# A change to a kernel

A Trainium2 kernel in raw Bass for eight cores. Each change is traced through the code before it is run; then its result is given, and at the end why.

## The inputs

From the reference program:

~~~python
D_MODEL = 1024
BATCH = 8
SEQ = 2048
DEPTH = 1
DEC_BATCH = 128
DEC_SEQ = 1
PAST_LEN = 16384
MIX = D_MODEL
POOL_WIDTH = MIX // 2
POOL_WINDOWS = (2, 4, 8, 16)
POOL_GROUPS = len(POOL_WINDOWS)
POOL_GROUP_W = POOL_WIDTH // POOL_GROUPS
POOL_HIST = max(POOL_WINDOWS) - 1
CONV_CH = MIX - POOL_WIDTH
CONV_K = 31
CONV_HIST = CONV_K - 1
IN_COLS = POOL_WIDTH + 2 * CONV_CH
N_MEM = 256
MEM_HEADS = 4
MEM_HEAD_DIM = D_MODEL // MEM_HEADS
D_FF = -(-8 * D_MODEL // (3 * 256)) * 256
EPS = 1e-6
def setup_inputs(seed: int = 0) -> dict:
    key = jax.random.key(seed)
    ks = jax.random.split(key, 32)
    f32 = jnp.float32
    def nrm(k, shape, scale=1.0):
        return jax.random.normal(k, shape, f32) * scale
    def gain(k, shape):
        return 1.0 + 0.05 * jax.random.normal(k, shape, f32)
    return {
        "x_prompt": nrm(ks[0], (BATCH, SEQ, D_MODEL)),
        "x_sample": nrm(ks[1], (DEC_BATCH, DEC_SEQ, D_MODEL)),
        "mem_prompt": nrm(ks[2], (BATCH, N_MEM, D_MODEL)),
        "state_pool": nrm(ks[3], (DEPTH, DEC_BATCH, POOL_HIST, POOL_WIDTH)),
        "state_conv": nrm(ks[4], (DEPTH, DEC_BATCH, CONV_HIST, CONV_CH), 0.5),
        "cache_mem_k": nrm(ks[5], (DEPTH, DEC_BATCH, N_MEM, MEM_HEADS, MEM_HEAD_DIM)),
        "cache_mem_v": nrm(ks[6], (DEPTH, DEC_BATCH, N_MEM, MEM_HEADS, MEM_HEAD_DIM)),
        "g_mix": gain(ks[7], (DEPTH, D_MODEL)),
        "w_in": nrm(ks[8], (DEPTH, D_MODEL, IN_COLS), D_MODEL ** -0.5),
        "pool_map_w": nrm(ks[9], (DEPTH, POOL_GROUPS, POOL_GROUP_W, POOL_GROUP_W), POOL_GROUP_W ** -0.5),
        "pool_map_b": nrm(ks[10], (DEPTH, POOL_WIDTH), 0.02),
        "pool_scale": gain(ks[11], (DEPTH, POOL_WIDTH)),
        "conv_dw_w": nrm(ks[12], (DEPTH, CONV_K, CONV_CH), CONV_K ** -0.5),
        "conv_dw_b": nrm(ks[13], (DEPTH, CONV_CH), 0.02),
        "conv_ln_g": gain(ks[14], (DEPTH, CONV_CH)),
        "conv_ln_b": nrm(ks[15], (DEPTH, CONV_CH), 0.02),
        "w_out": nrm(ks[16], (DEPTH, MIX, D_MODEL), MIX ** -0.5),
        "g_attn": gain(ks[17], (DEPTH, D_MODEL)),
        "g_mem": gain(ks[18], (DEPTH, D_MODEL)),
        "w_q": nrm(ks[19], (DEPTH, D_MODEL, D_MODEL), D_MODEL ** -0.5),
        "w_k": nrm(ks[20], (DEPTH, D_MODEL, D_MODEL), D_MODEL ** -0.5),
        "w_v": nrm(ks[21], (DEPTH, D_MODEL, D_MODEL), D_MODEL ** -0.5),
        "w_o": nrm(ks[22], (DEPTH, D_MODEL, D_MODEL), D_MODEL ** -0.5),
        "g_ffn": gain(ks[23], (DEPTH, D_MODEL)),
        "w_gate": nrm(ks[24], (DEPTH, D_MODEL, D_FF), D_MODEL ** -0.5),
        "w_up": nrm(ks[25], (DEPTH, D_MODEL, D_FF), D_MODEL ** -0.5),
        "w_down": nrm(ks[26], (DEPTH, D_FF, D_MODEL), D_FF ** -0.5),
        "g_final": gain(ks[27], (D_MODEL,)),
    }
~~~

## The kernel

This version passes the check below. Parts that the changes do not touch are left out, as marked.

~~~python
from contextlib import ExitStack
import numpy as np
import concourse.bass as bass
import concourse.mybir as mybir
from concourse.bass_utils import run_bass_kernel_spmd
F32 = mybir.dt.float32
BF16 = mybir.dt.bfloat16
AF = mybir.ActivationFunctionType
ALU = mybir.AluOpType
AX = mybir.AxisListType
D = 1024
SEQ = 2048
NS = 16
NMEM = 256
DFF = 2816
EPS = 1e-6
POOL_W = (2, 4, 8, 16)
CONV_K = 31
NCORES = 8
NT = NS + SEQ
TILES = ((0, 264), (264, 264), (528, 512), (1040, 512), (1552, 512))
QT = ((0, 1), (2,), (3,), (4,))
Q_OF = (0, 0, 1, 2, 3)
PROMPT = ((16, 248, 0), (0, 264, 248), (0, 512, 0), (0, 512, 0), (0, 512, 0))
ATT = (528, 1040, 1552, 16)
NU = 16
FFN_TILES = (2, 3, 4, 1, 0)
BLOCKS = ((0, 6), (6, 6), (12, 5), (17, 5))
NBK = len(BLOCKS)
C_GMIX, C_GATT, C_GFFN, C_GMEM, C_GFIN = 0, 8, 16, 24, 32
C_PB, C_PS, C_CB, C_LG, C_LB = 40, 44, 48, 52, 56
C_EPS, C_L16 = 60, 61
C_MASK = 64
C_IC = 96
C_WS = 160
C_CW = 288
C_CS = 416
NCON = 420
CONV_ORDER = np.arange(128).reshape(32, 4).T.ravel()
STAGE = {e: s for s, es in {
    "sample_sums": ("win_sp", "win_s", "ect", "ect_sum", "cy_s"),
    "softmax_stats": ("mx", "nb", "rc", "mx_s", "nb_s", "rc_s"),
    "norm_rstd": ("lnv", "rstd", "tln", "trs", "s_ln", "s_rstd"),
    "ln_steps": ("ln_mean", "ln_msq", "ln_var", "ln_sub"),
# ... lines 45 to 50 left out
class Signals:
    def __init__(self, nc, es):
        self.nc, self.es = nc, es
        self.sem, self.count, self.value, self.counting = {}, {}, {}, True
    def build(self):
        self.count, self.counting = {}, False
    def up(self, name, *key, by=1):
        stage = STAGE.get(name, name)
        if stage not in self.sem:
            self.sem[stage] = self.es.enter_context(self.nc.semaphore(stage))
        self.count[stage] = self.count.get(stage, 0) + by
        self.value[(name,) + key] = self.sem[stage], self.count[stage]
        return self.sem[stage], by
    def dma(self, name, *key):
        return self.up(name, *key, by=16)
    def at(self, *key):
        return (None, 1) if self.counting else self.value[key]
    def last(self, name):
        return self.sem[name], self.count[name]
class Counting:
    def __getattr__(self, name):
        return lambda *a, **k: self
class Banks:
    def __init__(self):
        self.next, self.freed_by, self.of = 0, {}, {}
    def take(self, freed_by, skip=(), tag=None):
        while self.next in skip:
            self.next = (self.next + 1) % 8
        b = self.next
        self.next = (b + 1) % 8
        old = self.freed_by.get(b)
        self.freed_by[b] = freed_by
        self.of[tag or freed_by] = b
        return b, old
def hcol(t):
    return 16 if t == 4 else TILES[t][0]
def norm_cols(key):
    if key[0] == "mem":
        return 0, NMEM
    if key[0] == "n2":
        return ATT[key[1]], 512
    return TILES[key[1]]
NORMS = ([("n1", 0), ("n1", 1), ("n1", 2), ("n1", 3), ("mem", 0), ("n1", 4)] + [("n2", a) for a in range(4)]
         + [("n3", t) for t in FFN_TILES] + [("n4", t) for t in FFN_TILES])
NORM_BEFORE = {k: NORMS[i - 1] for i, k in enumerate(NORMS) if i}
FFN_STEPS = [(bk, t, j) for bk in range(NBK) for t in FFN_TILES for j in range(BLOCKS[bk][1])]
TILE_STEPS = [(bk, t) for bk in range(NBK) for t in FFN_TILES]
GATES = [(0, 0), (0, 1), (1, 0), (1, 1), (0, 2), (1, 2), (0, 3), (1, 3)] + [(t, j) for t in (2, 3, 4) for j in range(4)]
WIN_AT = (0, 0, 1, 1)
def adder(key):
    if key in (("n1", 0), ("n1", 1)):
        return "sums"
    return "addg" if key == ("mem", 0) or key == ("n3", 2) or key[0] == "n2" and key[1] else "addv"
def late(t):
    return t <= 2
def acc_of(key):
    return 1 if key == ("n4", 0) else 2 if key[0] == "mem" else 0
def acc_before(key):
    before = [k for k in NORMS[:NORMS.index(key)] if acc_of(k) == acc_of(key) and adder(k) != "sums"]
    return before[-1] if before else None
def p_slot(n):
    return n % 2 if n < 4 else (2, 0, 1)[(n - 4) % 3]
P_BEFORE = {n: max([i for i in range(n) if p_slot(i) == p_slot(n)], default=None) for n in range(NU)}
def build_program():
    nc = bass.Bass("TRN2", target_bir_lowering=False)
    def din(name, shape):
        return nc.dram_tensor(name, list(shape), F32, kind="ExternalInput").ap()
    def dout(name, shape):
        return nc.dram_tensor(name, list(shape), F32, kind="ExternalOutput").ap()
    x_d = din("x", [128, 8, NT])
    mem_d = din("mem", [128, 8, NMEM])
    sp_d = din("sp", [128, 4, 15, NS])
    sc_d = din("sc", [128, 4, 30, NS])
    ck_d = din("ck", [NS, 128, 8, NMEM])
    cv_d = din("cv", [NS, 128, 2, D])
    w_in_d = din("w_in", [128, 12, 8, 128])
    wmap_d = din("wmap", [128, 4, 128])
    w_out_d = din("w_out", [128, 8, 8, 128])
    w_q_d = din("w_q", [128, 8, D])
    w_qt_d = din("w_qt", [128, 8, D])
    w_k_d = din("w_k", [128, 8, 8, 128])
    w_v_d = din("w_v", [128, 8, D])
    w_o_d = din("w_o", [128, 8, D])
    w_f_d = din("w_ffn", [22, 128, 3 * D])
    con_d = din("consts", [128, NCON])
    id_d = din("ident", [128, 128])
    y_d = dout("y", [128, 8, NT])
    pp_d = dout("pool_p", [128, 4, 15])
    ps_d = dout("pool_s", [128, 4, 15, NS])
    cp_d = dout("conv_p", [128, 4, 30])
    cs_d = dout("conv_s", [128, 4, 30, NS])
    ko_d = dout("k_out", [128, 8, NMEM])
    vo_d = dout("v_out", [128, 8, NMEM])
    with ExitStack() as es:
        arena = es.enter_context(nc.sbuf_tensor("arena", [128, 212736 // 2], BF16))[:]
        ps_t = es.enter_context(nc.psum_tensor("ps", [128, 8, 512], F32))
        signals = Signals(nc, es)
        def buf(off, nbytes, dtype=BF16, pattern=None, **kw):
            a = arena[:, off // 2:(off + nbytes) // 2]
            if dtype != BF16:
                a = a.bitcast(dtype)
            return a.rearrange(pattern, **kw) if pattern else a
        X = buf(0, 66048, F32, "p (k t) -> p k t", k=8)
        H = buf(66048, 33024, BF16, "p (k t) -> p k t", k=8)
        con = buf(99072, 1680, F32)
        pbs = buf(102800, 16, F32)
        cyp = buf(102816, 256, F32, "p (c b) -> p c b", c=4)
        idb = buf(100752, 256)
        ones = buf(101008, 256)
        onesf = buf(101264, 512, F32)
        wmap = buf(101776, 1024, BF16, "p (g d) -> p g d", g=4)
        F = 103168
        w_in = buf(F, 24576, BF16, "p (j k n) -> p j k n", j=12, k=8)
        w_out = buf(F + 24576, 16384, BF16, "p (d k n) -> p d k n", d=8, k=8)
        R = buf(F + 40960, 17280, BF16, "p (d q c x) -> p d q c x", d=2, q=4, c=2)
        G = buf(F + 58240, 4352, BF16, "p (c x) -> p c x", c=4)
        a = buf(F + 62592, 8432, F32, "p (c x) -> p c x", c=4)
        pt = buf(F + 71024, 4216, F32, "p (i x) -> p i x", i=2)
        sg = buf(F + 75240, 4096, F32, "p (i x) -> p i x", i=2)
        diag = buf(F + 79336, 8192, BF16, "p (g k j) -> p g k j", g=16, k=8)
        cy = buf(F + 87528, 8448, F32, "p (c x) -> p c x", c=4)
        cm = buf(F + 95976, 4224, F32, "p (i x) -> p i x", i=2)
        gl = buf(F + 100200, 512, F32, "p (c x) -> p c x", c=4)
        ss = buf(F + 100712, 640, F32, "p (k b) -> p k b", k=10)
        sqc = H[:, 0:4, 1552:2064]
        mnt = H[:, 4:8, 1552:2064].rearrange("p i (j m) -> p i j m", j=2)
        sc = X[:, 0:4, 1552:2048].rearrange("p c (t b) -> p c t b", b=NS)
        sp = X[:, 4:8, 1552:1808].rearrange("p c (t b) -> p c t b", b=NS)
        r2 = X[:, 4:6, 1808:2064]
        mem = buf(F + 32768, 8192, F32, "p (k m) -> p k m", k=8)
        ect = buf(F + 95976, 1984, F32, "p (t b) -> p t b", b=NS)
        wst = buf(F + 95976 + 2048, 2048, F32, "p (c t b) -> p c t b", c=4, b=NS)
        cys = buf(F + 101416, 256, F32, "p (c b) -> p c b", c=4)
        sq = buf(F + 102400, 4096, F32, "p (i x) -> p i x", i=2)
        acc0 = buf(F + 106496, 2048, F32)
        sm_ = buf(F + 108544, 1024, F32)
        w_k = buf(F, 16384, BF16, "p (j k n) -> p j k n", j=8, k=8)
        w_q = buf(F, 16384, BF16, "p (k n) -> p k n", k=8)
        w_o = buf(F, 16384, BF16, "p (k n) -> p k n", k=8)
        KT = buf(F + 16384, 4096, BF16, "p (k m) -> p k m", k=8)
        VT = KT
        kst = buf(F + 20480, 4096, F32, "p (i m) -> p i m", i=4)
        qz = buf(F + 20480, 4096, BF16, "p (k x) -> p k x", k=8)
        ring = buf(F + 24576, 12288, BF16, "p (i x) -> p i x", i=3)
        vst = buf(F + 36864, 4096, F32, "p (i m) -> p i m", i=4)
        pz = buf(F + 36864, 4096, BF16, "p (k x) -> p k x", k=8)
        w_qt = buf(F + 40960, 16384, BF16, "p (k n) -> p k n", k=8)
        N = buf(F + 40960, 16384, BF16, "p (k n) -> p k n", k=8)
        M = buf(F + 57344, 16384, BF16, "p (k n) -> p k n", k=8)
        w_v = buf(F + 73728, 16384, BF16, "p (k n) -> p k n", k=8)
        pT = buf(F + 90112, 8192, BF16, "p (k x) -> p k x", k=8)
        pr = [buf(F + o, 2048) for o in (98304, 100352, 86016)]
        stat = sm_[:, 0:48].rearrange("p (i w h) -> p i w h", i=3, w=4)
        rs16 = sm_[:, 48:64]
        st_s = sm_[:, 64:68]
        p_s = buf(F + 69632, 512)
        o_s = buf(F + 70144, 512)
        oT = buf(F + 70656, 512, BF16, "p (c x) -> p c x", c=2)
        WSLOT = ((73728, 79872, 57344, 63488, 40960, 47104), (90112, 24576, 30720, 0, 6144, 12288))
        wg = [[buf(F + o, 2048, BF16, "p (k n) -> p k n", k=8) for o in s] for s in WSLOT]
        wu = [[buf(F + o + 2048, 2048, BF16, "p (k n) -> p k n", k=8) for o in s] for s in WSLOT]
        wd = [[buf(F + o + 4096, 2048) for o in s] for s in WSLOT]
        wj = [[buf(F + o, 6144) for o in s] for s in WSLOT]
        fsg = buf(F + 86016, 4096, F32, "p (i x) -> p i x", i=2)
        inter = [buf(F + o, 6144, BF16, "p (j x) -> p j x", j=6) for o in (18432, 96256)]
        acc1 = buf(F + 53248, 2048, F32)
        acc = (acc0, acc1, sm_)
        late_scale = (pt[:, 0, 0:264], pt[:, 1, 0:264], r2)
        epsc = con[:, C_EPS:C_EPS + 1]
        def col(c, n=1):
            return con[:, c:c + n]
        def bank(i):
            return ps_t[:, i, :]
        def bank16(i):
            return ps_t[:, i, :].bitcast(BF16).rearrange("p (f t) -> p f t", f=8)
        def small(i):
            return ps_t[:, i, 0:128].rearrange("p (k b) -> p k b", k=8)
        def unit_cols(n):
            c0 = ATT[n // 4] + 128 * (n % 4)
            return slice(c0, c0 + 128)
        def j_loads():
            return [(bk, j) for bk, (j0, nj) in enumerate(BLOCKS) for j in range(nj)]
        banks_of = {}
        def B_(*key):
            return banks_of["of"][key]
        def tensor_program(e, S):
# ... lines 237 to 239 left out
            def bank_for(*freed_by, tag=None):
                b, old = banks.take(freed_by, skip, tag)
                if old:
                    e.wait_ge(*S.at(*old))
                return b
            def group(out, pairs):
                n = len(pairs)
                for i, (l, r) in enumerate(pairs):
                    ins = e.matmul(out=out, lhsT=l, rhs=r, start=(i == 0), stop=(i == n - 1))
                return ins
            def norm_sum(key):
                n = norm_cols(key)[1]
                b = bank_for("lnv", *key)
                if adder(key) == "sums":
                    for k in range(8):
                        e.wait_ge(*S.at("sq", *key, k))
                        e.matmul(out=bank(b)[:, 0:n], lhsT=onesf, rhs=sq[:, k % 2, 0:n], start=(k == 0), stop=(k == 7)).then_inc(
                            *S.up("sums", *key, k))
                    return
                e.wait_ge(*S.at(adder(key), *key, 7))
                e.matmul(out=bank(b)[:, 0:n], lhsT=onesf, rhs=acc[acc_of(key)][:, 0:n], start=True, stop=True).then_inc(
                    *S.up("sum", *key))
            def token_sums(at):
                key = ("n2", at)
                b = bank_for("tln", at)
                e.wait_ge(*S.at(adder(key), *key, 7))
                for u in range(4):
                    i = e.matmul(out=bank(b)[:, u:u + 1], lhsT=acc0[:, 128 * u:128 * u + 128], rhs=onesf[:, 0:1], start=True,
                                 stop=True)
                i.then_inc(*S.up("tsum", at))
            def w_in_pair(t, j):
                n, h0 = TILES[t][1], hcol(t)
                rhs = [H[:, k, h0:h0 + n] for k in range(8)]
                if t == 0:
                    e.wait_ge(*S.at("w_in%d" % j))
                b = bank_for("glu", t, j)
                for k in range(8):
                    if j == 0:
                        e.wait_ge(*S.at("h", "n1", t, k))
                    i = e.matmul(out=bank(b)[:, 0:n], lhsT=w_in[:, 2 * j, k, :], rhs=rhs[k], start=(k == 0), stop=(k == 7))
                i.then_inc(*S.up("v_ps", t, j))
                b = bank_for("gr" if late(t) else "sig", t, j)
                group(bank(b)[:, 0:n], [(w_in[:, 2 * j + 1, k, :], rhs[k]) for k in range(8)]).then_inc(*S.up("g_ps", t, j))
            def w_in_a(t):
                n, h0 = TILES[t][1], hcol(t)
                for j in range(4):
                    if t == 0 and j % 2 == 0:
                        e.wait_ge(*S.at("w_in%d" % (4 + j // 2)))
                    b = bank_for("a_dv" if late(t) else "a_sb", t, j)
                    group(bank(b)[:, 0:n], [(w_in[:, 8 + j, k, :], H[:, k, h0:h0 + n]) for k in range(8)]).then_inc(
                        *S.up("a_ps", t, j))
            def pool_map(q):
                for t in QT[q]:
                    n, h0 = TILES[t][1], hcol(t)
                    for g in range(4):
                        b = bank_for("pm", t, g)
                        if t == 0 and g == 0:
                            e.wait_ge(*S.at("wmap"))
                        if t == 0:
                            e.wait_ge(*S.at("pooled_s", g))
                        e.wait_ge(*S.at("pooled", q, g))
                        e.matmul(out=bank(b)[:, 0:n], lhsT=wmap[:, g, :], rhs=H[:, g, h0:h0 + n], start=True,
                                 stop=True).then_inc(*S.up("pm_ps", t, g))
            def conv(q, cs=range(4)):
                for c in cs:
                    b = bank_for("cyv", QT[q][-1], c)
                    if q == 0 and c == 0:
                        e.wait_ge(*S.at("diag"))
                    e.wait_ge(*S.at("rc%d" % (c // 2), q, 3))
                    for k in range(8):
                        for h in range(4):
                            i = e.matmul(out=bank(b)[32 * h:32 * h + 32, :], lhsT=diag[:, 4 * c + h, k, :],
                                         rhs=R[:, c // 2, h, c % 2, 4 * k:4 * k + 512], start=(k == 0), stop=(k == 7))
                    i.then_inc(*S.up("conv_ps", q, c))
            def ln_sums(t):
                n, h0 = TILES[t][1], hcol(t)
                b = bank_for("ln_mean", t)
                if t == 0:
                    e.wait_ge(*S.at("cys_cast"))
                e.wait_ge(*S.at("cyv", t, 3))
                group(bank(b)[:, 0:n], [(ones, H[:, 4 + c, h0:h0 + n]) for c in range(4)]).then_inc(*S.up("ln_ps", t, 0))
                b = bank_for("ln_var", t)
                e.wait_ge(*S.at("lsq", t, 3))
                group(bank(b)[:, 0:n], [(ones, sqc[:, c, 0:n]) for c in range(4)]).then_inc(*S.up("ln_ps", t, 1))
            def w_out_part(t, ds):
                n, h0 = TILES[t][1], hcol(t)
                for d in ds:
                    if d == 0:
                        e.wait_ge(*S.at("pm", t, 3))
                        e.wait_ge(*S.at("mixb", t, 3))
                    if t == 0 and d % 4 == 0:
                        e.wait_ge(*S.at("w_out%d" % (d // 4)))
                    b = bank_for("xo", t, d)
                    group(bank(b)[:, 0:n], [(w_out[:, d, k, :], H[:, k, h0:h0 + n]) for k in range(8)]
                          ).then_inc(*S.up("o_ps", t, d))
            def memory_rows(js, w, name, ready):
                for j in js:
                    if j % 2 == 0 and name == "k":
                        e.wait_ge(*S.at("w_k%d" % (j // 2)))
                    if j == 0:
                        if name == "v":
                            e.wait_ge(*S.at(ready))
                        e.wait_ge(*S.at("h", "mem", 0, 7))
                    b = bank_for(name + "_st", j)
                    group(bank(b)[:, 0:256], [(w(k, j), mnt[:, k // 2, k % 2, :]) for k in range(8)]
                          ).then_inc(*S.up(name + "_ps", j))
            def fold_k():
                e.wait_ge(*S.at("w_qt"))
                e.wait_ge(*S.at("KT", 7))
                for d in range(8):
                    for half in range(2):
                        b = bank_for(("Ma", "Mv")[half], d)
                        for hh in range(2):
                            h = 2 * half + hh
                            i = group(bank(b)[:, 256 * hh:256 * hh + 256],
                                      [(w_qt[:, 2 * h + ec, d * 128:(d + 1) * 128], KT[:, 2 * h + ec, :]) for ec in range(2)])
                        i.then_inc(*S.up("M_ps", d, half))
            def fold_v():
                e.wait_ge(*S.at("w_o"))
                e.wait_ge(*S.at("VT", 7))
                for i8 in range(8):
                    h, mc = i8 // 2, i8 % 2
                    for half in range(2):
                        b = bank_for(("Na", "Nv")[half], i8)
                        group(bank(b), [(VT[:, 2 * h + ec, mc * 128:mc * 128 + 128],
                                         w_o[:, 2 * h + ec, half * 512:(half + 1) * 512]) for ec in range(2)]).then_inc(
                            *S.up("N_ps", i8, half))
            def scores(n):
                if n == 0:
                    e.wait_ge(*S.at("Ma", 7))
                    e.wait_ge(*S.at("Mv", 7))
                if n % 4 == 0:
                    e.wait_ge(*S.at("h2", n // 4))
                for half in range(2):
                    b = bank_for("ex", n, 2 * half + 1)
                    group(bank(b), [(H[:, k, unit_cols(n)], M[:, k, half * 512:(half + 1) * 512]) for k in range(8)]).then_inc(
                        *S.up("s_ps", n, half))
            def turn(n):
                b = bank_for("pT", n)
                if n == 0:
                    e.wait_ge(*S.at("idb"))
                e.wait_ge(*S.at("prob", n, 3))
                for i8 in range(8):
                    i = e.transpose(out=bank16(b)[:, i8, :], in_=pr[p_slot(n)][:, i8 * 128:(i8 + 1) * 128], identity=idb)
                i.then_inc(*S.up("t_ps", n))
            def values(at):
                if at == 0:
                    e.wait_ge(*S.at("Na", 7))
                    e.wait_ge(*S.at("Nv", 7))
                e.wait_ge(*S.at("pT", 4 * at + 3))
                for d in range(8):
                    b = bank_for("xa", at, d)
                    group(bank(b), [(N[:, i8, d * 128:(d + 1) * 128], pT[:, i8, :]) for i8 in range(8)]).then_inc(
                        *S.up("av_ps", at, d))
# ... lines 394 to 405 left out
            def sample_turn():
                b = bank_for("pz")
                e.wait_ge(*S.at("p_s"))
                for mc in range(2):
                    i = e.transpose(out=bank16(b)[:, mc, :], in_=p_s[:, mc * 128:mc * 128 + 128], identity=idb)
                i.then_inc(*S.up("ts_ps"))
# ... lines 412 to 422 left out
            def sample_o_turn():
                b = bank_for("oT")
                e.wait_ge(*S.at("o_s"))
                for c in range(2):
                    i = e.transpose(out=bank16(b)[:, c, :], in_=o_s[:, c * 128:c * 128 + 128], identity=idb)
                i.then_inc(*S.up("to_ps"))
            def sample_out():
                b = bank_for("xs")
                e.wait_ge(*S.at("oT"))
                for d in range(8):
                    i = group(small(b)[:, d, :], [(w_o[:, i8, d * 128:(d + 1) * 128],
                                                   oT[:, i8 % 2, 32 * (i8 // 2):32 * (i8 // 2) + 16]) for i8 in range(8)])
                i.then_inc(*S.up("xs_ps"))
# ... lines 436 to 535 left out
            def down(bk, t, i):
                nj, n = BLOCKS[bk][1], TILES[t][1]
                e.wait_ge(*S.at("inter", bk, t, nj - 1))
                for d in range(8):
                    b = bank_for("xf", bk, t, d)
                    group(bank(b)[:, 0:n], [(wd[bk % 2][j][:, d * 128:(d + 1) * 128], inter[i % 2][:, j, 0:n]) for j in range(nj)]
                          ).then_inc(*S.up("d_ps", bk, t, d))
# ... lines 543 to 582 left out
        def scalar_program(e, S):
# ... lines 584 to 610 left out
            def sigmoid(t, j):
                n = TILES[t][1]
                i = GATES.index((t, j))
                if late(t):
                    e.wait_ge(*S.at("gr", t, j))
                    e.activation(out=sg[:, i % 2, 0:n], in_=sg[:, i % 2, 0:n], func=AF.Sigmoid).then_inc(*S.up("sig", t, j))
                else:
                    e.wait_ge(*S.at("g_ps", t, j))
                    e.wait_ge(*S.at("glu", *GATES[i - 2]))
                    e.activation(out=sg[:, i % 2, 0:n], in_=bank(B_("sig", t, j))[:, 0:n], func=AF.Sigmoid).then_inc(
                        *S.up("sig", t, j))
            def a_copies(t):
                c0, n, o = PROMPT[t]
                for j in range(4):
                    e.wait_ge(*S.at("a_ps", t, j))
                    src = bank(B_("a_sb", t, j))
                    if j == 0:
                        e.wait_ge(*S.at("a_halo", Q_OF[t]))
                    e.activation(out=a[:, j, 15 + o:15 + o + n], in_=src[:, c0:c0 + n], func=AF.Copy).then_inc(
                        *S.up("a_sb", t, j))
            def conv_copy(q, cs=range(4)):
                for c in cs:
                    e.wait_ge(*S.at("conv_ps", q, c))
                    src = bank(B_("cyv", QT[q][-1], c))
                    e.wait_ge(*S.at("a_ps", QT[q][-1], 3))
                    if q and c == 0:
                        e.wait_ge(*S.at("mixb", QT[q - 1][-1], 3))
                    for t in QT[q]:
                        c0, n, o = PROMPT[t]
                        y0 = 264 * (t == 1) + c0
# ... lines 641 to 644 left out
            def conv_sample():
                e.wait_ge(*S.at("cyp"))
                e.activation(out=cy[:, :, 0:NS], in_=cyp, func=AF.Copy).then_inc(*S.up("cy_sample"))
                e.activation(out=H[:, 4:8, 0:NS], in_=cyp, func=AF.Copy).then_inc(*S.up("cys_cast"))
            def ln_squares(t):
                n, y0 = TILES[t][1], 264 * (t == 1)
                for c in range(4):
                    e.wait_ge(*S.at("cyv", t, c))
                    if t == 0 and c == 0:
                        e.wait_ge(*S.at("cy_sample"))
                    if t > 0 and c == 0:
                        e.wait_ge(*S.at("ln_ps", t - 1, 1))
                    e.activation(out=sqc[:, c, 0:n], in_=cy[:, c, y0:y0 + n], func=AF.Square).then_inc(*S.up("lsq", t, c))
            def ln_rstd(t):
                n, y0 = TILES[t][1], 264 * (t == 1)
                r = cm[:, 1, y0:y0 + n]
                e.wait_ge(*S.at("ln_var", t))
                e.activation(out=r, in_=r, func=AF.Ln, bias=epsc, scale=1.0).then_inc(*S.up("ln_ln", t))
                e.wait_ge(*S.at("ln_ln", t))
                e.activation(out=r, in_=r, func=AF.Exp, scale=-0.5).then_inc(*S.up("ln_rstd", t))
            def ln_silu(t):
                n, y0, h0 = TILES[t][1], 264 * (t == 1), hcol(t)
                for c in range(4):
                    e.wait_ge(*S.at("ln_y", t, c))
                    e.activation(out=H[:, 4 + c, h0:h0 + n], in_=cy[:, c, y0:y0 + n], func=AF.Silu, scale=col(C_LG + c),
                                 bias=col(C_LB + c)).then_inc(*S.up("mixb", t, c))
            def mapped(t):
                n, h0 = TILES[t][1], hcol(t)
                for g in range(4):
                    e.wait_ge(*S.at("pm_ps", t, g))
                    if t == 0 and g == 0:
                        e.wait_ge(*S.at("pbs"))
                    e.activation(out=H[:, g, h0:h0 + n], in_=bank(B_("pm", t, g))[:, 0:n], func=AF.Identity,
                                 scale=col(C_PS + g), bias=pbs[:, g:g + 1]).then_inc(*S.up("pm", t, g))
            def memory_copy(js, name, stage, store):
                for j in js:
                    e.wait_ge(*S.at(name + "_ps", j))
                    if j >= 4:
                        e.wait_ge(*S.at(store + "%d" % (j % 4), name, j - 4))
                        e.wait_ge(*S.at({"k": "KT", "v": "VT"}[name], j - 4))
                    e.activation(out=stage[:, j % 4, :], in_=bank(B_(name + "_st", j))[:, 0:256], func=AF.Copy).then_inc(
                        *S.up(name + "_st", j))
            def token_rstd(at):
                r = rs16[:, 4 * at:4 * at + 4]
                e.wait_ge(*S.at("tsum", at))
                e.activation(out=r, in_=bank(B_("tln", at))[:, 0:4], func=AF.Ln, scale=1.0 / D, bias=epsc).then_inc(
                    *S.up("tln", at))
                e.wait_ge(*S.at("tln", at))
                e.activation(out=r, in_=r, func=AF.Exp, scale=-0.5, bias=col(C_L16)).then_inc(*S.up("trs", at))
# ... lines 694 to 704 left out
            def turned(n):
                e.wait_ge(*S.at("t_ps", n))
                if n % 4 == 0 and n:
                    e.wait_ge(*S.at("av_ps", n // 4 - 1, 7))
                u = n % 4
                e.activation(out=pT[:, :, 128 * u:128 * u + 128], in_=bank16(B_("pT", n)), func=AF.Copy).then_inc(*S.up("pT", n))
# ... lines 711 to 876 left out
        def vector_program(e, S):
            def norm_rows(key, gain, dst, src=None, ks=range(8)):
                c0, n = norm_cols(key)
                src = X if src is None else src
                e.wait_ge(*S.at("rstd", *key))
                for k in ks:
                    e.scalar_tensor_tensor(out=dst(k), in0=src[:, k, c0:c0 + n], scalar=col(gain + k),
                                           in1=acc[acc_of(key)][:, 0:n], op0=ALU.mult, op1=ALU.mult).then_inc(
                        *S.up("h", *key, k))
            def h_late(t):
                c0, n = TILES[t]
                for k in range(8):
                    if t < 2 and k == 0:
                        e.wait_ge(*S.at("x%d" % t))
                    if t == 2 and k % 4 == 0:
                        e.wait_ge(*S.at("x2%s" % "ab"[k // 4]))
                    e.tensor_scalar(out=H[:, k, c0:c0 + n], in0=X[:, k, c0:c0 + n], scalar1=col(C_GMIX + k), scalar2=None,
                                    op0=ALU.mult).then_inc(*S.up("h", "n1", t, k))
            def by_scale(t, out, src):
                r = late_scale[t]
                if t == 2:
                    out, src = [v.rearrange("p (i x) -> p i x", i=2) for v in (out, src)]
                return e.tensor_tensor(out=out, in0=src, in1=r, op=ALU.mult)
            def gate(t, j):
                n, i = TILES[t][1], GATES.index((t, j))
                e.wait_ge(*S.at("g_ps", t, j))
                if j == 0:
                    e.wait_ge(*S.at("rstd", "n1", t))
                if i >= 2:
                    e.wait_ge(*S.at("glu", *GATES[i - 2]))
                by_scale(t, sg[:, i % 2, 0:n], bank(B_("gr", t, j))[:, 0:n]).then_inc(*S.up("gr", t, j))
            def a_late(t):
                c0, n, o = PROMPT[t]
                r = late_scale[t]
                for j in range(4):
                    e.wait_ge(*S.at("a_ps", t, j))
                    src = bank(B_("a_dv", t, j))
                    if t == 2 and j == 0:
                        e.wait_ge(*S.at("a_halo", 1))
                    if t == 0:
                        e.tensor_tensor(out=sp[:, j, 15, :], in0=src[:, 0:NS], in1=r[:, 0:NS], op=ALU.mult).then_inc(
                            *S.up("as", j))
                    out = a[:, j, 15 + o:15 + o + n]
                    if t == 2:
                        by_scale(t, out, src).then_inc(*S.up("a_dv", t, j))
                    else:
                        e.tensor_tensor(out=out, in0=src[:, c0:c0 + n], in1=r[:, c0:c0 + n], op=ALU.mult).then_inc(
                            *S.up("a_dv", t, j))
            def h1(t):
                h0, n = hcol(t), TILES[t][1]
                if t == 4:
                    e.wait_ge(*S.at("o_ps", 1, 7))
                norm_rows(("n1", t), C_GMIX, lambda k: H[:, k, h0:h0 + n])
            def h3(t, ks=range(8)):
                c0, n = TILES[t]
                if t >= 2:
                    e.wait_ge(*S.at("s_ps", 4 * (t - 2) + 3, 1))
                else:
                    e.wait_ge(*S.at("s_ps", 15, 1))
                norm_rows(("n3", t), C_GFFN, lambda k: H[:, k, c0:c0 + n], ks=ks)
            def final(t):
                c0, n = TILES[t]
                norm_rows(("n4", t), C_GFIN, lambda k: X[:, k, c0:c0 + n])
            def glu(t, j):
                c0, n, o = PROMPT[t]
                e.wait_ge(*S.at("v_ps", t, j))
                e.wait_ge(*S.at("sig", t, j))
                v = bank(B_("glu", t, j))
                s = sg[:, GATES.index((t, j)) % 2, :]
                if late(t):
                    by_scale(t, s[:, 0:TILES[t][1]], s[:, 0:TILES[t][1]]).then_inc(*S.up("sr", t, j))
                    e.wait_ge(*S.at("sr", t, j))
                if t == 0:
                    if j == 0:
                        e.wait_ge(*S.at("g0"))
                    e.tensor_tensor(out=sc[:, j, 30, :], in0=v[:, 0:NS], in1=s[:, 0:NS], op=ALU.mult).then_inc(
                        *S.up("glu_s", j))
                if t >= 2:
                    e.wait_ge(*S.at("rc%d" % (j // 2), Q_OF[t] - 1, 3))
                    e.tensor_copy(out=G[:, j, 0:30], in_=G[:, j, 512:542]).then_inc(*S.up("g_halo", t, j))
                if t == 4:
                    e.tensor_tensor(out=gl[:, j, :], in0=v[:, 480:512], in1=s[:, 480:512], op=ALU.mult).then_inc(
                        *S.up("gl", j))
                if t >= 2:
                    e.wait_ge(*S.at("g_halo", t, j))
                e.tensor_tensor(out=G[:, j, 30 + o:30 + o + n], in0=v[:, c0:c0 + n], in1=s[:, c0:c0 + n], op=ALU.mult
                                ).then_inc(*S.up("glu", t, j))
            def ln_stats(t):
                n, y0 = TILES[t][1], 264 * (t == 1)
                mean, var = cm[:, 0, y0:y0 + n], cm[:, 1, y0:y0 + n]
                if t == 0:
                    e.wait_ge(*S.at("cy_s", 3))
                    e.wait_ge(*S.at("pooled_s", 3))
                e.wait_ge(*S.at("ln_ps", t, 0))
                e.tensor_scalar(out=mean, in0=bank(B_("ln_mean", t))[:, 0:n], scalar1=1.0 / 512, scalar2=None,
                                op0=ALU.mult).then_inc(*S.up("ln_mean", t))
                e.wait_ge(*S.at("ln_mean", t))
                e.tensor_tensor(out=var, in0=mean, in1=mean, op=ALU.mult).then_inc(*S.up("ln_msq", t))
                e.wait_ge(*S.at("ln_msq", t))
                e.wait_ge(*S.at("ln_ps", t, 1))
                e.scalar_tensor_tensor(out=var, in0=bank(B_("ln_var", t))[:, 0:n], scalar=1.0 / 512, in1=var,
                                       op0=ALU.mult, op1=ALU.subtract).then_inc(*S.up("ln_var", t))
            def ln_centre(t):
                n, y0 = TILES[t][1], 264 * (t == 1)
                for c in range(4):
                    e.wait_ge(*S.at("lsq", t, c))
                    y = cy[:, c, y0:y0 + n]
                    e.tensor_tensor(out=y, in0=y, in1=cm[:, 0, y0:y0 + n], op=ALU.subtract).then_inc(*S.up("ln_sub", t, c))
            def ln_scale(t):
                n, y0 = TILES[t][1], 264 * (t == 1)
                e.wait_ge(*S.at("ln_rstd", t))
                for c in range(4):
                    e.wait_ge(*S.at("ln_sub", t, c))
                    y = cy[:, c, y0:y0 + n]
                    e.tensor_tensor(out=y, in0=y, in1=cm[:, 1, y0:y0 + n], op=ALU.mult).then_inc(*S.up("ln_y", t, c))
            def out_adds(t, ds):
                c0, n = TILES[t]
                for d in ds:
                    e.wait_ge(*S.at("o_ps", t, d))
                    x = X[:, d, c0:c0 + n]
                    e.tensor_tensor(out=x, in0=x, in1=bank(B_("xo", t, d))[:, 0:n], op=ALU.add).then_inc(*S.up("xo", t, d))
            def value_adds(at, between=None):
                c0 = ATT[at]
                for d in range(8):
                    if between:
                        between(d)
                    e.wait_ge(*S.at("av_ps", at, d))
                    x = X[:, d, c0:c0 + 512]
                    e.tensor_tensor(out=x, in0=x, in1=bank(B_("xa", at, d)), op=ALU.add).then_inc(*S.up("xa", at, d))
            def ffn_adds(bk, t):
                c0, n = TILES[t]
                for d in range(8):
                    e.wait_ge(*S.at("d_ps", bk, t, d))
                    x = X[:, d, c0:c0 + n]
                    e.tensor_tensor(out=x, in0=x, in1=bank(B_("xf", bk, t, d))[:, 0:n], op=ALU.add).then_inc(
                        *S.up("xf", bk, t, d))
            def h2(at, ready):
                c0 = ATT[at]
                for r in ready:
                    e.wait_ge(*S.at(*r))
                for k in range(8):
                    i = e.tensor_scalar(out=H[:, k, c0:c0 + 512], in0=X[:, k, c0:c0 + 512], scalar1=col(C_GATT + k), scalar2=None,
                                        op0=ALU.mult)
                i.then_inc(*S.up("h2", at))
            def memory_cast(js, name, stage, dst):
                for j in js:
                    e.wait_ge(*S.at(name + "_st", j))
                    e.tensor_copy(out=dst[:, j, :], in_=stage[:, j % 4, :]).then_inc(*S.up({"k": "KT", "v": "VT"}[name], j))
# ... lines 1025 to 1035 left out
            def probabilities(n):
                i = n % 3
                e.wait_ge(*S.at("ex", n, 3))
                e.reciprocal(out=stat[:, i, 3, :], in_=stat[:, i, 2, :]).then_inc(*S.up("rc", n))
                e.wait_ge(*S.at("rc", n))
                for h in range(4):
                    p = pr[p_slot(n)][:, h * 256:(h + 1) * 256]
                    e.tensor_scalar(out=p, in0=p, scalar1=stat[:, i, 3, h:h + 1], scalar2=None, op0=ALU.mult).then_inc(
                        *S.up("prob", n, h))
# ... lines 1045 to 1062 left out
            for i in range(1, 8):
                gate(*GATES[i])
                glu(*GATES[i - 1])
            glu(1, 3)
            h_late(2)
            chunk_adds(e, S, ("n1", 2), 1, 8)
            gate(2, 0)
            gate(2, 1)
            glu(2, 0)
            chunk_adds(e, S, ("n1", 3), 1, 4)
            gate(2, 2)
            glu(2, 1)
            chunk_adds(e, S, ("n1", 3), 4, 8)
            gate(2, 3)
            glu(2, 2)
            glu(2, 3)
            a_late(0)
            a_late(1)
            h1(3)
            norm_rows(("mem", 0), C_GMEM, lambda k: mnt[:, k // 2, k % 2, :], src=mem)
            glu(3, 0)
            ln_stats(0)
            ln_centre(0)
            ln_stats(1)
            ln_centre(1)
            glu(3, 1)
            ln_scale(0)
            glu(3, 2)
            ln_scale(1)
            glu(3, 3)
            a_late(2)
            out_adds(0, range(4))
# ... lines 1095 to 1101 left out
            h1(4)
            glu(4, 0)
            glu(4, 1)
            glu(4, 2)
            glu(4, 3)
            out_adds(2, range(4))
            ln_stats(3)
# ... lines 1109 to 1214 left out
        def gpsimd_program(e, S):
            def pooled(q, g):
                h0 = 16 if q == 0 else hcol(QT[q][0])
                w, src, x = POOL_W[g], pt[:, WIN_AT[g], :], a[:, g, :]
                if g == 0:
                    e.wait_ge(*S.at("a_ps", QT[q][-1], 3))
                e.wait_ge(*S.at("win", q, g))
                o = 15
# ... lines 1223 to 1233 left out
            def pooled_sample():
                e.wait_ge(*S.at("a_ps", 0, 3))
                for g in range(4):
                    e.wait_ge(*S.at("win_s", g))
                    e.tensor_scalar(out=wst[:, g, 0, :], in0=wst[:, g, 0, :], scalar1=1.0 / POOL_W[g], scalar2=None, op0=ALU.mult
                                    ).then_inc(*S.up("mean_s", g))
                    e.wait_ge(*S.at("mean_s", g))
                    e.tensor_tensor(out=H[:, g, 0:NS], in0=wst[:, g, 0, :], in1=sp[:, g, 15, :], op=ALU.subtract).then_inc(
                        *S.up("pooled_s", g))
            def windows(q, gs=range(4)):
                for g in gs:
                    w = POOL_W[g]
                    for t in QT[q]:
                        if not late(t):
                            e.wait_ge(*S.at("a_sb", t, g))
# ... lines 1249 to 1268 left out
            def a_halo(q):
                e.wait_ge(*S.at("pooled", q - 1, 3))
                e.tensor_copy(out=a[:, :, 0:15], in_=a[:, :, 512:527]).then_inc(*S.up("a_halo", q))
# ... lines 1272 to 1304 left out
            def adds(key, k1, k2):
                chunk_adds(e, S, key, k1, k2)
            def load_kv(i):
                if i >= 3:
                    e.wait_ge(*S.at("kv_used", i - 3))
                src = ck_d[i] if i < NS else cv_d[i - NS]
                e.dma_start(out=ring[:, i % 3, :], in_=src.rearrange("p c n -> p (c n)")).then_inc(*S.dma("kv%d" % (i % 3), i))
            def load_j(bk, j):
                if bk >= 2:
                    e.wait_ge(*S.at("d_ps", bk - 2, 0, 7))
                e.dma_start(out=wj[bk % 2][j], in_=w_f_d[BLOCKS[bk][0] + j]).then_inc(*S.dma("wj%d%d" % (bk % 2, j), bk))
            def load_w_in(i):
                e.dma_start(out=w_in[:, 2 * i:2 * i + 2], in_=w_in_d[:, 2 * i:2 * i + 2]).then_inc(*S.dma("w_in%d" % i))
            load_w_in(0)
            e.memset(onesf, 1.0).then_inc(*S.up("onesf"))
# ... lines 1320 to 1333 left out
            e.wait_ge(*S.at("w_in5"))
            e.dma_start(out=wmap, in_=wmap_d).then_inc(*S.dma("wmap"))
            e.dma_start(out=idb, in_=id_d).then_inc(*S.dma("idb"))
            e.dma_start(out=w_out[:, 0:4], in_=w_out_d[:, 0:4]).then_inc(*S.dma("w_out0"))
            sample_windows()
            pooled_sample()
            e.wait_ge(*S.at("h", "mem", 0, 7))
            e.dma_start(out=w_out[:, 4:8], in_=w_out_d[:, 4:8]).then_inc(*S.dma("w_out1"))
            windows(0)
            a_halo(1)
# ... lines 1344 to 1346 left out
            for i in range(4):
                e.wait_ge(*S.at("g_ps", 4, i))
                e.dma_start(out=w_k[:, 2 * i:2 * i + 2], in_=w_k_d[:, 2 * i:2 * i + 2]).then_inc(*S.dma("w_k%d" % i))
            a_halo(3)
            windows(3, (0, 1))
            e.wait_ge(*S.at("conv_ps", 3, 3))
            e.dma_start(out=w_qt, in_=w_qt_d).then_inc(*S.dma("w_qt"))
            windows(3, (2, 3))
            e.wait_ge(*S.at("k_ps", 7))
            e.dma_start(out=w_q, in_=w_q_d).then_inc(*S.dma("w_q"))
            for i in range(4):
                e.wait_ge(*S.at("kv_store%d" % i, "k", 4 + i))
            e.wait_ge(*S.at("KT", 7))
            e.memset(qz, 0.0).then_inc(*S.up("qz0"))
            e.wait_ge(*S.at("mixb", 4, 3))
            e.wait_ge(*S.at("pooled", 3, 3))
            e.dma_start(out=w_v, in_=w_v_d).then_inc(*S.dma("w_v"))
            e.wait_ge(*S.at("q_ps"))
            e.dma_start(out=w_o, in_=w_o_d).then_inc(*S.dma("w_o"))
            e.wait_ge(*S.at("o_ps", 4, 7))
            for i in range(3):
                load_kv(i)
            for n in range(NU):
                if n < 3:
                    adds(("n2", 1), max(3 * n, 1), min(3 * n + 3, 8))
                if n == 3:
                    e.wait_ge(*S.at("v_ps", 7))
                    load_j(0, 0)
                    load_j(0, 1)
                    for i in range(4):
                        e.wait_ge(*S.at("kv_store%d" % i, "v", 4 + i))
                    e.wait_ge(*S.at("VT", 7))
                    e.memset(pz, 0.0).then_inc(*S.up("pz0"))
                if n in (4, 5):
                    adds(("n2", 2), max(4 * n - 16, 1), 4 * n - 12)
                if n == 6:
                    adds(("n2", 3), 1, 8)
                if n == 10:
                    adds(("n3", 2), 1, 8)
                if n >= 2:
                    load_kv(n + 1)
                if n == 15:
                    e.wait_ge(*S.at("s_ps", 15, 1))
                    load_j(0, 2)
                    load_j(0, 3)
            load_kv(17)
            load_kv(18)
            e.wait_ge(*S.at("av_ps", 3, 7))
            load_j(0, 4)
            load_j(0, 5)
            load_kv(19)
            for i in range(20, 32):
                load_kv(i)
            load_j(1, 0)
            e.wait_ge(*S.at("kv_used", 31))
            load_j(1, 1)
            load_j(1, 2)
            e.wait_ge(*S.at("xs_ps"))
            load_j(1, 3)
            load_j(1, 4)
            load_j(1, 5)
            for bk in (2, 3):
                for j in range(BLOCKS[bk][1]):
                    load_j(bk, j)
        def sync_program(e, S):
            def load_x(t):
                c0, n = TILES[t]
                e.dma_start(out=X[:, :, c0:c0 + n], in_=x_d[:, :, c0:c0 + n]).then_inc(*S.dma("x%d" % t))
            def load_x_halves(t):
                c0, n = TILES[t]
                for i in range(2):
                    e.dma_start(out=X[:, 4 * i:4 * i + 4, c0:c0 + n], in_=x_d[:, 4 * i:4 * i + 4, c0:c0 + n]).then_inc(
                        *S.dma("x%d%s" % (t, "ab"[i])))
            def shifted(q):
                for c in (0, 2):
                    for t in QT[q]:
                        e.wait_ge(*S.at("glu", t, c + 1))
                    if q:
                        e.wait_ge(*S.at("conv_ps", q - 1, c + 1))
                    for s in range(4):
                        e.dma_start(out=R[32 * s:32 * s + 32, c // 2], in_=G[:, c:c + 2, s:s + 540]).then_inc(
                            *S.dma("rc%d" % (c // 2), q, s))
            e.dma_start(out=con, in_=con_d).then_inc(*S.dma("con"))
            load_x(0)
            e.wait_ge(*S.at("x0"))
            load_x(1)
            e.wait_ge(*S.at("w_in1"))
            load_x_halves(2)
            e.wait_ge(*S.at("x2b"))
            e.dma_start(out=sc[:, :, 0:30, :], in_=sc_d).then_inc(*S.dma("sc"))
            load_x_halves(3)
            shifted(0)
            e.wait_ge(*S.at("w_in5"))
            e.dma_start(out=mem, in_=mem_d).then_inc(*S.dma("mem"))
            e.dma_start(out=sp[:, :, 0:15, :], in_=sp_d).then_inc(*S.dma("sp"))
            e.wait_ge(*S.at("cy_s", 3))
            for i in range(4):
                e.dma_start(out=cyp[32 * i:32 * i + 32], in_=cys[i:128:4]).then_inc(*S.dma("cyp"))
            e.dma_start(out=cs_d, in_=sc[:, :, 1:31, :]).then_inc(*S.dma("cs"))
            e.wait_ge(*S.at("sp"))
            e.wait_ge(*S.at("as", 3))
            e.dma_start(out=ps_d, in_=sp[:, :, 1:16, :]).then_inc(*S.dma("ps"))
            shifted(1)
            e.wait_ge(*S.at("pooled_s", 3))
            e.wait_ge(*S.at("a_dv", 2, 3))
            e.wait_ge(*S.at("ps"))
            e.wait_ge(*S.at("cs"))
            load_x(4)
            shifted(2)
            shifted(3)
            e.wait_ge(*S.at("a_sb", 4, 3))
            e.dma_start(out=pp_d, in_=a[:, :, 512:527]).then_inc(*S.dma("pp"))
            e.wait_ge(*S.at("gl", 3))
            e.dma_start(out=cp_d, in_=gl[:, :, 2:32]).then_inc(*S.dma("cp"))
            for j in range(8):
                e.wait_ge(*S.at("k_st", j))
                e.dma_start(out=ko_d[:, j, :], in_=kst[:, j % 4, :]).then_inc(*S.dma("kv_store%d" % (j % 4), "k", j))
            for j in range(8):
                e.wait_ge(*S.at("v_st", j))
                e.dma_start(out=vo_d[:, j, :], in_=vst[:, j % 4, :]).then_inc(*S.dma("kv_store%d" % (j % 4), "v", j))
            for t in FFN_TILES:
                c0, n = TILES[t]
                e.wait_ge(*S.at("h", "n4", t, 3))
                e.dma_start(out=y_d[:, 0:4, c0:c0 + n], in_=X[:, 0:4, c0:c0 + n]).then_inc(*S.dma("y_store"))
                e.wait_ge(*S.at("h", "n4", t, 7))
                e.dma_start(out=y_d[:, 4:8, c0:c0 + n], in_=X[:, 4:8, c0:c0 + n]).then_inc(*S.dma("y_store"))
            for name in ("ps", "cs", "pp", "cp", "y_store", "kv_store0", "kv_store1", "kv_store2", "kv_store3"):
                e.wait_ge(*S.last(name))
        programs = (tensor_program, scalar_program, vector_program, gpsimd_program, sync_program)
        for program in programs:
            program(Counting(), signals)
        signals.build()
        with nc.Block() as block:
            @block.tensor
            def _(e):
                tensor_program(e, signals)
            @block.scalar
            def _(e):
                scalar_program(e, signals)
            @block.vector
            def _(e):
                vector_program(e, signals)
            @block.gpsimd
            def _(e):
                gpsimd_program(e, signals)
            @block.sync
            def _(e):
                sync_program(e, signals)
    return nc
_NC_CACHE = {}
def _rows(w):
    return np.ascontiguousarray(w.reshape(-1, 128, w.shape[-1]).transpose(1, 0, 2))
def _consts():
    c = np.zeros((128, NCON), np.float32)
    for g, w in enumerate(POOL_W):
        for t in range(16):
            c[:, C_IC + 16 * g + t] = 1.0 / min(w, t + 1)
    c[:, C_EPS] = EPS
    c[:, C_L16] = np.log(0.0625)
    c[:, C_MASK:C_MASK + 32] = np.tile(np.eye(32, dtype=np.float32), (4, 1))
    return c
# ... lines 1508 to 1512 left out
    def fm(v, n):
        return f(v).reshape(n, 128).T
# ... lines 1515 to 1555 left out
def _unrows(a):
    return np.ascontiguousarray(a.transpose(2, 1, 0).reshape(a.shape[2], -1))
def _state(a):
    return np.ascontiguousarray(a.transpose(3, 2, 1, 0).reshape(a.shape[3], a.shape[2], 512))
# ... lines 1560 to 1579 left out
~~~

## The check

Each version is built for the chip and then run in the instruction-level simulator with its race detector on. The run must end, and the outputs must be finite and agree with the reference within bounds. A version can fail by a data race, a semaphore race, a deadlock, NaN or inf, wrong values, a read of memory that it has not written, or a refusal by the build. The simulator fills memory that was never written with NaN and refuses most reads of bytes that still belong to an earlier tile.

## Change 1, to the kernel above

~~~diff
--- before.py
+++ after.py
@@ -162,7 +162,7 @@
         F = 103168
         w_in = buf(F, 24576, BF16, "p (j k n) -> p j k n", j=12, k=8)
         w_out = buf(F + 24576, 16384, BF16, "p (d k n) -> p d k n", d=8, k=8)
-        R = buf(F + 40960, 17280, BF16, "p (d q c x) -> p d q c x", d=2, q=4, c=2)
+        R = buf(F + 40960, 17280, BF16, "p (q c x) -> p q c x", q=4, c=4)
         G = buf(F + 58240, 4352, BF16, "p (c x) -> p c x", c=4)
         a = buf(F + 62592, 8432, F32, "p (c x) -> p c x", c=4)
         pt = buf(F + 71024, 4216, F32, "p (i x) -> p i x", i=2)
@@ -305,11 +305,11 @@
                     b = bank_for("cyv", QT[q][-1], c)
                     if q == 0 and c == 0:
                         e.wait_ge(*S.at("diag"))
-                    e.wait_ge(*S.at("rc%d" % (c // 2), q, 3))
+                    e.wait_ge(*S.at("rc", q, 3))
                     for k in range(8):
                         for h in range(4):
                             i = e.matmul(out=bank(b)[32 * h:32 * h + 32, :], lhsT=diag[:, 4 * c + h, k, :],
-                                         rhs=R[:, c // 2, h, c % 2, 4 * k:4 * k + 512], start=(k == 0), stop=(k == 7))
+                                         rhs=R[:, h, c, 4 * k:4 * k + 512], start=(k == 0), stop=(k == 7))
                     i.then_inc(*S.up("conv_ps", q, c))
             def ln_sums(t):
                 n, h0 = TILES[t][1], hcol(t)
@@ -952,7 +952,7 @@
                     e.tensor_tensor(out=sc[:, j, 30, :], in0=v[:, 0:NS], in1=s[:, 0:NS], op=ALU.mult).then_inc(
                         *S.up("glu_s", j))
                 if t >= 2:
-                    e.wait_ge(*S.at("rc%d" % (j // 2), Q_OF[t] - 1, 3))
+                    e.wait_ge(*S.at("rc", Q_OF[t] - 1, 3))
                     e.tensor_copy(out=G[:, j, 0:30], in_=G[:, j, 512:542]).then_inc(*S.up("g_halo", t, j))
                 if t == 4:
                     e.tensor_tensor(out=gl[:, j, :], in0=v[:, 480:512], in1=s[:, 480:512], op=ALU.mult).then_inc(
@@ -1418,14 +1418,12 @@
                     e.dma_start(out=X[:, 4 * i:4 * i + 4, c0:c0 + n], in_=x_d[:, 4 * i:4 * i + 4, c0:c0 + n]).then_inc(
                         *S.dma("x%d%s" % (t, "ab"[i])))
             def shifted(q):
-                for c in (0, 2):
-                    for t in QT[q]:
-                        e.wait_ge(*S.at("glu", t, c + 1))
-                    if q:
-                        e.wait_ge(*S.at("conv_ps", q - 1, c + 1))
-                    for s in range(4):
-                        e.dma_start(out=R[32 * s:32 * s + 32, c // 2], in_=G[:, c:c + 2, s:s + 540]).then_inc(
-                            *S.dma("rc%d" % (c // 2), q, s))
+                for t in QT[q]:
+                    e.wait_ge(*S.at("glu", t, 3))
+                if q:
+                    e.wait_ge(*S.at("conv_ps", q - 1, 3))
+                for s in range(4):
+                    e.dma_start(out=R[32 * s:32 * s + 32], in_=G[:, :, s:s + 540]).then_inc(*S.dma("rc", q, s))
             e.dma_start(out=con, in_=con_d).then_inc(*S.dma("con"))
             load_x(0)
             e.wait_ge(*S.at("x0"))
~~~

### Trace

1. The diff, hunk by hunk.
- Buffer hunk: `R` keeps offset F + 40960 and 17280 bytes, but its view changes from `d q c x` (2, 4, 2, 540) to `q c x` (4, 4, 540).
- `conv` hunk: the wait moves from `rc0`/`rc1` to `S.at("rc", q, 3)`, and the rhs becomes `R[:, h, c, 4 * k:4 * k + 512]`.
- `glu` hunk: the wait before the halo copy becomes `S.at("rc", Q_OF[t] - 1, 3)`.
- `shifted` hunk: two passes of four DMAs become one pass of four. They carry all four channel groups and raise `S.dma("rc", q, s)`. The waits become `glu(t, 3)` for every t and `conv_ps(q - 1, 3)`.

2. Shapes of the new view. Per partition it holds 4 * 4 * 540 = 8640 bf16 elements, or 17280 bytes, so the size matches. `G` is 4352 bytes = 4 * 544 bf16. With s = 3 the slice is 3:543, inside 544. The DMA source is [128, 4, 540] = 276480 elements and the destination is [32, 4, 4, 540] = 276480 elements. In flat order, source partition 4a + b lands in partition a, q = b. The old form moved [128, 2, 540] into [32, 4, 2, 540] with the same folding.

3. The rhs reads. For k = 0 the columns are 0:512, for k = 4 they are 16:528, and for k = 7 they are 28:540, all inside 540. Index h selects the folded quarter and c the channel group, which is where step 2 puts them. The operand keeps 128 partitions and a unit step of 512 elements, so it is as legal for TensorE as before.

4. Are the merged waits enough to cover the data? `shifted(0)` waits for `glu(0, 3)` and `glu(1, 3)`. The Vector program issues `glu` for j = 0..3 of each tile in increasing order, and each raises the semaphore on its own completion. If "glu" counts in its own stage, the value for j = 3 is reached only after all four increments. Whether lines 45 to 50 place "glu" in a stage is left out. For q = 1 the wait `conv_ps(0, 3)` likewise stands after c = 0, 1, 2 of the PE's in-order matmuls, so overwriting all of `R` after it is covered.

5. Does the loss of the half split close a cycle by itself? `glu(3, 0)` used to need `rc0` of q = 1, and now needs the full transfer of q = 1. That transfer needs `conv_ps(0, 3)`, which needs R of q = 0 and `glu` of tiles 0 and 1. Those come earlier in the Vector stream. The old `glu(3, 2)` needed the same fact later in the Vector stream. The tensor order between is left out, so no cycle is claimed from this dependency.

6. The new semaphore name. Who else uses "rc"? `Signals.up` begins with `stage = STAGE.get(name, name)`. The printed table holds `"softmax_stats": ("mx", "nb", "rc", "mx_s", "nb_s", "rc_s")`. So `S.dma("rc", q, s)`, which is `self.up(name, *key, by=16)`, does not get a semaphore of its own. It increments `softmax_stats`. The old names `rc0` and `rc1` do not occur in the printed entries of that table.

7. Do the keys collide? `probabilities` has `e.reciprocal(...).then_inc(*S.up("rc", n))`, key ("rc", n). The DMA key is ("rc", q, s), with three entries. The dictionary keeps them apart, so no value is overwritten. The semaphore and its running count are shared nonetheless.

8. The values handed out. The counting pass runs `programs = (tensor_program, scalar_program, vector_program, gpsimd_program, sync_program)` in that order, and `up` does `self.count[stage] = self.count.get(stage, 0) + by`. All increments of `softmax_stats` in the Vector program, and any in the scalar program, are therefore numbered before the first one of Sync. Call their total V. The reciprocal alone gives one per softmax unit. The calls to `probabilities` are among lines left out, but `turn(n)` waits for `prob` of (n, 3), which the printed `probabilities` raises, with NU = 16 units. So V is at least 16 if each unit's call is present, and `mx`, `nb` and the sample names can only add to it.
 The DMA values follow:
 - ("rc", 0, 0) = V + 16, ("rc", 0, 3) = V + 64.
 - ("rc", 1, 3) = V + 128.
 - ("rc", 3, 3) = V + 256.
 The build pass resets the count and numbers in the same order, with the waits already taken from `self.value`. PE waits are emitted from the counting pass's values, which are these.

9. Running it. Sync issues `shifted(0)` once `glu(1, 3)` is done. Four DMAs add 64, so `softmax_stats` stands at 64 when they land. `conv(0)` on the PE waits for V + 64, at least 80. The missing V must come from the softmax increments.

10. Can those arrive first? The Vector engine reaches `glu(2, 0)` early, before any attention work. There t = 2, `Q_OF[2] - 1` = 0, and the wait is `S.at("rc", 0, 3)`, again V + 64. The Vector reciprocals that make up at least 16 of V sit behind this wait in the same instruction stream, in `probabilities`, which also needs `ex`, thus scores and `h2`. The skill's overview of the NeuronCore states that each engine has its own instruction stream and synchronises only through semaphores; nothing later in the Vector stream can pass its blocked wait.

11. Could Sync supply the difference with more DMAs? The next on this semaphore are those of `shifted(1)`. They come after `glu(2, 3)`, since QT[1] = (2,), and after `conv_ps(0, 3)`. The first is behind the blocked Vector wait and the second behind the blocked PE wait. The value stays at 64. Both engines wait for ever.

12. Two other consequences, checked for order. The softmax waits have small thresholds, and 64 already exceeds some of them, so they would be released early. The Vector engine never gets that far. The scalar engine's consumers, `exps` among them, are left out, but the scores they use need the PE beyond `conv(0)`. The mix of +16 and +1 on one semaphore departs from the DMA skill's rule to dedicate a semaphore to DMA. The Trainium skill does not say that a builder refuses it.

13. Weighing. The buffer layout, the DMA folding and the reads of `R` hold. The deciding fault is the name "rc", which aliases into `softmax_stats` and lifts the q = 0 threshold from 64 to V + 64. This happens on every schedule, at the first halo copy of `glu(2, 0)` and at `conv(0)`. The early release in the softmax lies behind that block. The forecast is a hang, with Vector and PE waiting on `softmax_stats` and Sync waiting on them in `shifted(1)`.

Verdict before the run: it deadlocks (chance of passing: 3 in 100).

### Result

The version deadlocked.

~~~text
DeadlockException: Deadlock detected!
simulate(): machine quiescent with 5 timeline(s) still parked — deadlock:
  Core 0: DVE waits for SP, SP waits for DVE.
  Core 0: DVE is stuck at I-7700 (EventSemaphore, just before kernel.py:956): softmax_stats (Sem162) is 64 and must be >= 131. SP I-10069 (DMACopy, kernel.py:1426) would add 16, but comes 4 instructions after I-10065, where SP is stuck; 78 more instructions would add to it.
  Core 0: SP is stuck at I-10065 (EventSemaphore, just before kernel.py:1446): as (Sem151) is 0 and must be >= 4. DVE I-7756 (TensorTensor, kernel.py:917) would add 1, but comes 56 instructions after I-7700, where DVE is stuck; 3 more instructions would add to it.
  Core 0: ACT is stuck at I-6392 (EventSemaphore, just before kernel.py:595): addv (Sem149) is 7 and must be >= 8. DVE I-7706 (TensorTensor, kernel.py:875) would add 1, but comes 6 instructions after I-7700, where DVE is stuck; 83 more instructions would add to it.
  Core 0: PE is stuck at I-311 (EventSemaphore, just before kernel.py:248): glu (Sem148) is 8 and must be >= 9. DVE I-7703 (TensorTensor, kernel.py:962) would add 1, but comes 3 instructions after I-7700, where DVE is stuck; 11 more instructions would add to it.
  Core 0: PL is stuck at I-9566 (EventSemaphore, just before kernel.py:875): sq (Sem121) is 26 and must be >= 34. ACT I-6393 (Activation, kernel.py:595) would add 1, but comes 1 instruction after I-6392, where ACT is stuck; 133 more instructions would add to it.
~~~

## Trying a fix

Steps 6 to 8 found it: `S.dma("rc", q, s)` counts on `softmax_stats`. DVE's 131 is V + 64, so V = 67; the 64 present are `shifted(0)`'s. SP, though, stops before `shifted(1)`, at `as`, and PE at `glu` 9. The transfers need their own semaphore; `rc0` had one.

~~~diff
--- before.py
+++ after.py
@@ -306,5 +306,5 @@
                     if q == 0 and c == 0:
                         e.wait_ge(*S.at("diag"))
-                    e.wait_ge(*S.at("rc", q, 3))
+                    e.wait_ge(*S.at("rc0", q, 3))
                     for k in range(8):
                         for h in range(4):
@@ -953,5 +953,5 @@
                         *S.up("glu_s", j))
                 if t >= 2:
-                    e.wait_ge(*S.at("rc", Q_OF[t] - 1, 3))
+                    e.wait_ge(*S.at("rc0", Q_OF[t] - 1, 3))
                     e.tensor_copy(out=G[:, j, 0:30], in_=G[:, j, 512:542]).then_inc(*S.up("g_halo", t, j))
                 if t == 4:
@@ -1424,5 +1424,5 @@
                     e.wait_ge(*S.at("conv_ps", q - 1, 3))
                 for s in range(4):
-                    e.dma_start(out=R[32 * s:32 * s + 32], in_=G[:, :, s:s + 540]).then_inc(*S.dma("rc", q, s))
+                    e.dma_start(out=R[32 * s:32 * s + 32], in_=G[:, :, s:s + 540]).then_inc(*S.dma("rc0", q, s))
             e.dma_start(out=con, in_=con_d).then_inc(*S.dma("con"))
             load_x(0)
~~~

With `rc0` the thresholds become 64, 128, 192 and 256, reached by four transfers per q, and `softmax_stats` counts softmax steps alone again. Each later `shifted` follows `glu` of its tiles and `conv_ps(q - 1, 3)`, hence the waits on the earlier count. The remaining risk is a cycle: `glu(3, 0)` now needs `conv_ps(0, 3)`, and the order of the PE calls is left out. That weighs little, since `glu(3, 2)` needed it before. Chance of passing: 87 in 100.

The patched version passed the check.

The patched version passed, so the merged view, the folded transfers and the later waits hold together; it was not run on a chip. The patch cures the fault: the increment and both waits move to `rc0`, outside the softmax count. It gives up no part of the change, and no order is added beyond the change's own. The forecast's remaining risk, a cycle through `glu(3, 0)` in left-out PE order, did not show. The three lines were not tested singly.

## Why change 1 failed

`Signals.up` begins with `stage = STAGE.get(name, name)`, so a name listed in `STAGE` counts on its stage's semaphore, whatever its key. The rule comes from the code. `rc0` and `rc1`, which are not printed `STAGE` entries, protected the kernel before the change. The skill's page on hangs names an unsatisfiable set of waits as a usual cause. A chip would hang as well, since each engine runs its own stream and waits in it (not run).

The trace in hindsight. The forecast of a hang was right, and steps 6 to 10 decided it: the alias, the numbering and the blocked `glu(2, 0)`. The threshold is 131, within step 9's "at least 80".

Step 13 names the right fault but is false for PE and Sync: "Vector and PE waiting on `softmax_stats`" and "Sync waiting on them in `shifted(1)`". PE is parked with `glu` at 8 of 9, short of `conv(0)`, and SP with `as` at 0 of 4, before `shifted(1)`. Step 11 left out that `as` wait, and the "blocked PE wait" it names, at `conv(0)`, was never reached.

Step 4's doubt about `glu` is settled: it reads 8 after two tiles. Step 8's unit calls lay in left-out lines. The early softmax release of step 12 was never reached; the patched version's use of `rc0` removes it.

To carry over. When a change renames a signal in code that maps names to shared semaphores, look the new name up in that map. If it is there, recount the thresholds in program order, including increments that run later than the wait.
